# A change to a kernel

A Trainium2 kernel in raw Bass for eight cores. Each change is traced through the code before it is run; then its result is given, and at the end why.

## The inputs

From the reference program:

~~~python
D_MODEL = 1024
BATCH = 8
SEQ = 2048
DEPTH = 2
HEAD_DIM = 64
POOL_GROUPS = 4
POOL_WINDOWS = (2, 4, 8, 16)
POOL_GROUP_DIM = 128
POOL_WIDTH = POOL_GROUPS * POOL_GROUP_DIM
DIFF_HEADS = 4
DIFF_QK = DIFF_HEADS * 2 * HEAD_DIM
DIFF_V_DIM = 2 * HEAD_DIM
DIFF_V = DIFF_HEADS * DIFF_V_DIM
FOX_HEADS = 8
FOX_QK = FOX_HEADS * HEAD_DIM
FOX_V = FOX_HEADS * HEAD_DIM
N_BRANCH = 3
BRANCH_WIDTH = 512
ROT_DIM = HEAD_DIM // 4
ROPE_THETA = 500000.0
Q_BLOCK = 128
PLE_DIM = 256
N_GROUPS = 4
EXPERTS_PER_GROUP = 4
N_EXPERTS = N_GROUPS * EXPERTS_PER_GROUP
TOP_K = 2
D_EXPERT = 256
RMS_EPS = 1e-6
IN_SPLITS = (POOL_WIDTH, DIFF_QK, DIFF_QK, DIFF_V, FOX_QK, FOX_QK, FOX_V, FOX_HEADS, N_BRANCH * D_MODEL)
IN_WIDTH = sum(IN_SPLITS)
def setup_inputs(seed: int = 0) -> dict:
    key = jax.random.key(seed)
    ks = jax.random.split(key, 32)
    f32 = jnp.float32
    L, D = DEPTH, D_MODEL
    def nrm(k, shape, scale):
        return jax.random.normal(k, shape, f32) * scale
    def gain(k, shape):
        return 1.0 + 0.05 * jax.random.normal(k, shape, f32)
    return {
        "x": nrm(ks[0], (BATCH, SEQ, D), 1.0),
        "p": nrm(ks[1], (L, BATCH, SEQ, PLE_DIM), 1.0),
        "positions": jnp.broadcast_to(jnp.arange(SEQ, dtype=jnp.int32), (BATCH, SEQ)),
        "attn_norm_g": gain(ks[2], (L, D)),
        "w_in": nrm(ks[3], (L, D, IN_WIDTH), D ** -0.5),
        "pool_w": nrm(ks[4], (L, POOL_GROUPS, POOL_GROUP_DIM, POOL_GROUP_DIM), POOL_GROUP_DIM ** -0.5),
        "pool_scale": gain(ks[5], (L, POOL_WIDTH)),
        "diff_qn_g": gain(ks[6], (L, HEAD_DIM)),
        "diff_kn_g": gain(ks[7], (L, HEAD_DIM)),
        "diff_lambda": nrm(ks[8], (L, 4, HEAD_DIM), 0.1),
        "diff_subln_g": gain(ks[9], (L, DIFF_V_DIM)),
        "fox_qn_g": gain(ks[10], (L, HEAD_DIM)),
        "fox_kn_g": gain(ks[11], (L, HEAD_DIM)),
        "fox_forget_b": 2.0 + 0.1 * jax.random.normal(ks[12], (L, FOX_HEADS), f32),
        "w_branch": nrm(ks[13], (L, N_BRANCH, BRANCH_WIDTH, D), BRANCH_WIDTH ** -0.5),
        "w_out": nrm(ks[14], (L, D, D), D ** -0.5),
        "ffn_norm_g": gain(ks[15], (L, D)),
        "w_route_group": nrm(ks[16], (L, D, N_GROUPS), D ** -0.5),
        "b_route_group": nrm(ks[17], (L, N_GROUPS), 0.01),
        "w_route_expert": nrm(ks[18], (L, D, N_EXPERTS), D ** -0.5),
        "b_route_expert": nrm(ks[19], (L, N_EXPERTS), 0.01),
        "moe_w_gate": nrm(ks[20], (L, N_EXPERTS, D, D_EXPERT), D ** -0.5),
        "moe_w_up": nrm(ks[21], (L, N_EXPERTS, D, D_EXPERT), D ** -0.5),
        "moe_w_down": nrm(ks[22], (L, N_EXPERTS, D_EXPERT, D), D_EXPERT ** -0.5),
        "ple_norm_g": gain(ks[23], (L, D)),
        "w_ple_gate": nrm(ks[24], (L, D, D), D ** -0.5),
        "w_ple": nrm(ks[25], (L, PLE_DIM, D), PLE_DIM ** -0.5),
    }
~~~

## The kernel

This version passes the check below. Parts that the changes do not touch are left out, as marked.

~~~python
import contextlib
import math
import numpy as np
import concourse.bass as bass
import concourse.mybir as mybir
from concourse.bass_utils import run_bass_kernel_spmd
# ... lines 7 to 12 stand in the diff
S = 2048
D = 1024
NT = 16
NQ = 4
# ... lines 17 to 22 stand in the diff
        self.sem, self.name, self.table, self.n = sem, name, table, 0
    def up(self, *key):
        return self.add(1, key)
    def dma(self, *key):
        return self.add(16, key)
    def add(self, by, key):
# ... lines 29 to 31 left out
    def at(self, *key):
        return self.sem, self.table.get((self.name,) + key, 1) if self.table.get("counting") else self.table[(self.name,) + key]
# ... lines 34 to 40 left out
def emit(nc, NL, layer0, table):
    def din(name, shape, dt=F32):
        return nc.dram_tensor(name, list(shape), dt, kind="ExternalInput").ap()
# ... lines 44 to 59 left out
    ffn_g_d = din("ffn_norm_g", [NL, D])
    wrg_d = din("w_route_group", [NL, D, 4])
# ... lines 62 to 74 stand in the diff
        es.enter_context(nc.allow_non_contiguous_dma(reason="tiny per-layer parameter vectors"))
        def sb(name, shape, dt):
            return es.enter_context(nc.sbuf_tensor(name, list(shape), dt))
        def sig(name):
            return Sig(es.enter_context(nc.semaphore(name)), name, table)
        x_sb = sb("x_sb", [128, NT, D], F32)
        hT = sb("hT", [128, 8, S], BF16)
        wsl = [sb("wsl%d" % i, [128, 4096], BF16) for i in range(2)]
        yT = sb("yT", [128, 12, S], BF16)
        R16 = sb("R16", [128, 8192], BF16)
        PR = sb("PR", [128, 8, 512], BF16)
        TFa = sb("TFa", [128, 4, 512], F32)
        TF = [TFa[:, i, :] for i in range(4)]
        TB = [sb("TB%d" % i, [128, 1024], BF16) for i in range(2)]
        g_bc = TFa[:, 0:2, :].rearrange("p a c -> p (a c)")
        ident_f = sb("ident_f", [128, 128], F32)
        ones_f = sb("ones_f", [128, 128], F32)
        tri_f = sb("tri_f", [128, 128], F32)
        sel_last = sb("sel_last", [128, 128], F32)
        ident_b = sb("ident_b", [128, 128], BF16)
# ... lines 95 to 103 left out
        Gc = sb("Gc", [128, NT, 8], F32)
        Gend = sb("Gend", [128, NT, 8], F32)
# ... lines 106 to 112 stand in the diff
        ic16 = sb("ic16", [128, 4, 16], F32)
        lamt = TFa[:, 3, 0:256]
# ... lines 115 to 118 left out
        TB1f = TB[1][:].bitcast(F32)
        LG = TB1f[:, 0:64].rearrange("p (t c) -> p t c", c=4)
        RP = TB1f[:, 64:128].rearrange("p (t c) -> p t c", c=4)
        RS = TB1f[:, 128:256].rearrange("p (a t) -> p a t", a=8)
        LE = TFa[:, 2, 0:256].rearrange("p (t c) -> p t c", c=16)
# ... lines 124 to 130 stand in the diff
        sn = sb("sn", [128, 48], F32)
        PSa = es.enter_context(nc.psum_tensor("PSa", [128, 8, 512], F32))
        pb = [PSa[:, i, :] for i in range(8)]
        def pbb(i):
            return pb[i].bitcast(BF16)
        R16f = R16[:].bitcast(F32)
# ... lines 137 to 143 left out
        U = [R16f[:, i * 528:(i + 1) * 528] for i in range(3)]
        DB = R16[:, 4096:4608]
        QK = R16[:, 0:4096].rearrange("p (a s) -> p a s", a=2)
        Vu = R16[:, 4096:8192].rearrange("p (t c) -> p t c", t=NT)
# ... lines 148 to 158 stand in the diff
        def tsl(t):
            return slice(t * 128, (t + 1) * 128)
        def qsl(q):
            return slice(q * 512, (q + 1) * 512)
        const_pool, const_dve, rope_dve, rope_act, pos_pe = sig("const_pool"), sig("const_dve"), sig("rope_dve"), sig("rope_act"), sig("pos_pe")
        x_load = [sig("x_load%d" % i) for i in range(4)]
        x_store = [sig("x_store%d" % i) for i in range(4)]
        pos_load, gain_load, qkg_load, ffb_load = sig("pos_load"), sig("gain_load"), [sig("qkg_load%d" % i) for i in range(2)], sig("ffb_load")
# ... lines 167 to 173 stand in the diff
        fz_mm, z_dve, z_act, zsum_mm, G_dve, Gsel_mm = (sig(n) for n in ("fz_mm", "z_dve", "z_act", "zsum_mm", "G_dve", "Gsel_mm"))
        pu_mm, pu_halo, pu_act, pu_sum, pu_diff, pw_mm, pw_act = (sig(n) for n in ("pu_mm", "pu_halo", "pu_act", "pu_sum", "pu_diff", "pw_mm", "pw_act"))
        qkv_mm, qk_sq, qk_sum, qk_rs, qk_norm, qk_gain, qk_cast, qk_rot, qk_tp, qk_copy, v_copy, bias_dve = (
            sig(n) for n in ("qkv_mm", "qk_sq", "qk_sum", "qk_rs", "qk_norm", "qk_gain", "qk_cast", "qk_rot", "qk_tp", "qk_copy", "v_copy", "bias_dve"))
# ... lines 178 to 186 stand in the diff
        LAST = {q: 2 * (q + 1) * (q + 2) - 1 for q in range(NQ)}
        def br_no(half, dc, n, q):
            return ((half * 4 + dc) * 3 + n) * 4 + q
        slot_order = []
        slot_end = []
        for li_ in range(NL):
            slot_order.append(("pool", li_))
            slot_end.append((pu_mm, (li_, 15)))
            for u_ in UNITS:
                slot_order.append(("unit", li_, u_))
                slot_end.append((qkv_mm, (li_, u_, 3)))
# ... lines 198 to 206 stand in the diff
        slot_no = {k: i for i, k in enumerate(slot_order)}
        def slot_free(e, *use):
            n = slot_no[use]
            if n >= 2:
                s, key = slot_end[n - 2]
                e.wait_ge(*s.at(*key))
        def w_view(use, a, n):
            return wsl[slot_no[use] % 2][:, 0:n].rearrange("p (k c) -> p k c", k=a)
        def x_final(e, li, n, t):
            if n == 0 and li == 0:
                e.wait_ge(*x_load[t // 4].at())
            elif n == 0:
                e.wait_ge(*x_ple.at(li - 1, t, 1))
# ... lines 220 to 226 stand in the diff
            e.dma_start(out=g_bc, in_=norm_g[n][li].partition_broadcast(128)).then_inc(*gain_load.dma(li, n))
        def norm_act(e, li, n):
# ... lines 229 to 240 left out
        def norm_dve(e, li, n):
            for t in range(NT):
                e.wait_ge(*sq_done.at(li, n, t))
                e.tensor_reduce(sn[:, t:t + 1], TB[t % 2][:], AX.X, ALU.add).then_inc(*sum_done.up(li, n, t))
            e.wait_ge(*root_done.at(li, n))
            e.reciprocal(sn[:, 32:48], sn[:, 16:32]).then_inc(*rinv_done.up(li, n))
# ... lines 247 to 252 stand in the diff
        def norm_pe(e, li, n):
            for t in range(NT):
# ... lines 255 to 262 stand in the diff
            for i, (qg, kg) in enumerate(((dqg_d, dkg_d), (fqg_d, fkg_d))):
                e.dma_start(out=qkg[i][:, 0:64], in_=qg[li].partition_broadcast(128)).then_inc(*qkg_load[i].dma(li, 0))
                e.dma_start(out=qkg[i][:, 64:128], in_=qg[li].partition_broadcast(128)).then_inc(*qkg_load[i].dma(li, 1))
                e.dma_start(out=qkg[i][:, 128:192], in_=kg[li].partition_broadcast(128)).then_inc(*qkg_load[i].dma(li, 2))
# ... lines 267 to 345 left out
        def pooling_pe(e, li):
            use = ("pool", li)
            wv = w_view(use, 8, 4096)
            e.wait_ge(*wsl_load[slot_no[use] % 2].at(use))
            e.wait_ge(*poolw_load.at(li))
            for it in range(16):
# ... lines 352 to 354 left out
                for k in range(8):
                    ins = e.matmul(pb[4 + it % 2], wv[:, k, g * 128:(g + 1) * 128], hT[:, k, qsl(q)], start=(k == 0), stop=(k == 7))
                ins.then_inc(*pu_mm.up(li, it))
                e.wait_ge(*pu_diff.at(li, it))
                if it:
                    e.wait_ge(*pw_act.at(li, it - 1))
# ... lines 361 to 366 stand in the diff
                if it:
                    e.wait_ge(*pu_diff.at(li, it - 1))
                    e.wait_ge(*pu_halo.at(li, it - 1, 1))
                e.copy(U[0][:, 16:528], pb[4 + it % 2]).then_inc(*pu_act.up(li, it))
                e.wait_ge(*pw_mm.at(li, it))
                e.activation(yT[:, g, qsl(q)], pb[6], AF.Copy, scale=pools[:, g:g + 1]).then_inc(*pw_act.up(li, it))
        def pooling_dve(e, li):
# ... lines 374 to 378 left out
            for it in range(16):
# ... lines 380 to 383 left out
                src, sh = U[0], 1
                for step in range(g + 1):
# ... lines 386 to 388 left out
                    src, sh = dst, 2 * sh
# ... lines 390 to 398 left out
        def unit_pool(e, li, u):
# ... lines 400 to 403 left out
            wv = w_view(use, 8, 3072)
            sem = wsl_load[slot_no[use] % 2]
            slot_free(e, *use)
# ... lines 407 to 412 stand in the diff
            return PR[:, 0:2, :].rearrange("p a c -> p (a c)"), PRf[:, 1024:2048], PRf[:, 512:1024], 48
# ... lines 414 to 416 left out
        def proj_mm(e, li, u, tg):
            wv = w_view(("unit", li, u), 8, 3072)
# ... lines 419 to 747 left out
        def branch_dve(e, li):
            for half in range(2):
# ... lines 750 to 769 left out
                for t in range(NT):
                    for cg in range(2):
                        e.wait_ge(*out_mm.at(li, half, t, cg))
                        e.tensor_tensor(x_sb[:, t, cg * 512:(cg + 1) * 512], x_sb[:, t, cg * 512:(cg + 1) * 512], pb[4 + (2 * t + cg) % 4], ALU.add).then_inc(*x_out.up(li, half, t, cg))
# ... lines 774 to 783 stand in the diff
            e.dma_start(out=b_r[:, 0:4], in_=brg_d[li].partition_broadcast(128)).then_inc(*br_load.dma(li, 0))
            e.dma_start(out=b_r[:, 4:20], in_=bre_d[li].partition_broadcast(128)).then_inc(*br_load.dma(li))
        def route_pe(e, li):
            e.wait_ge(*wr_load.at(li))
            e.wait_ge(*hT_done.at(li, 1, NT - 1))
            for t in range(NT):
# ... lines 790 to 800 stand in the diff
            e.wait_ge(*r_dve.at(li, "de"))
            e.activation(RA, RA, AF.Exp).then_inc(*r_act.up(li, 1))
        def route_dve(e, li):
            def bc4(ap):
                return ap.unsqueeze(2).to_broadcast([128, NT, 4])
# ... lines 806 to 810 left out
            e.tensor_tensor(LG, pl[:, :, 0:4], b_r[:, 0:4].unsqueeze(1).to_broadcast([128, NT, 4]), ALU.add).then_inc(*r_dve.up(li, "lg"))
            e.tensor_tensor(LE, pl[:, :, 4:20], b_r[:, 4:20].unsqueeze(1).to_broadcast([128, NT, 16]), ALU.add).then_inc(*r_dve.up(li, "le"))
            e.wait_ge(*r_dve.at(li, "le"))
            e.tensor_reduce(gmax, LG, AX.X, ALU.max).then_inc(*r_dve.up(li, "gmax"))
# ... lines 815 to 824 stand in the diff
            e.wait_ge(*r_dve.at(li, "lsel"))
            e.tensor_reduce(m1, LE, AX.X, ALU.max).then_inc(*r_dve.up(li, "m1"))
            e.wait_ge(*r_dve.at(li, "m1"))
# ... lines 828 to 831 left out
            e.tensor_reduce(m2, RB, AX.X, ALU.max).then_inc(*r_dve.up(li, "m2"))
# ... lines 833 to 838 left out
            e.tensor_reduce(wsum, RA, AX.X, ALU.add).then_inc(*r_dve.up(li, "wsum"))
            e.wait_ge(*r_dve.at(li, "wsum"))
            e.tensor_tensor(coef, wsum, gsum, ALU.mult).then_inc(*r_dve.up(li, "den"))
            e.wait_ge(*r_dve.at(li, "den"))
# ... lines 843 to 939 stand in the diff
                if t >= 2:
                    e.wait_ge(*pt_act.at(li, t - 2))
                for k in range(2):
                    ins = e.transpose(pbb(2 + t % 2)[:, k * 128:(k + 1) * 128], PB[:, t, k * 128:(k + 1) * 128], ident_b[:])
# ... lines 944 to 947 left out
            for cg in range(2):
                use = ("ple", li, cg)
                wv = w_view(use, 8, 4096)
                e.wait_ge(*wsl_load[slot_no[use] % 2].at(use))
                for t in range(NT):
# ... lines 953 to 956 left out
                    for k in range(8):
                        ins = e.matmul(pb[ba], hT[:, k, tsl(t)], wv[:, k, :], start=(k == 0), stop=(k == 7))
# ... lines 959 to 984 left out
        def const_of_pool(e):
# ... lines 986 to 992 left out
            e.affine_select(sel_last[:], ones_f[:], [[0, 128]], ALU.is_equal, 0.0, base=-127, channel_multiplier=1).then_inc(*const_pool.up(1))
# ... lines 994 to 999 stand in the diff
            e.wait_ge(*const_pool.at(2))
            for g in range(4):
# ... lines 1002 to 1007 stand in the diff
            e.tensor_copy(post[:], pb[0][:, 0:NT]).then_inc(*rope_dve.up("post"))
# ... lines 1009 to 1070 left out
        def _(e):
            const_of_dve(e)
            for li in range(NL):
# ... lines 1074 to 1078 left out
                    unit_dve(e, li, u)
                branch_dve(e, li)
# ... lines 1081 to 1086 stand in the diff
        def _(e):
            const_of_pool(e)
            for li in range(NL):
                params_pool(e, li)
                pooling_pool(e, li)
                for u in UNITS:
                    unit_pool(e, li, u)
# ... lines 1094 to 1099 stand in the diff
        def _(e):
# ... lines 1101 to 1111 stand in the diff
                e.dma_start(out=ov[:, 4 * i:4 * i + 4, :], in_=x_sb[:, 4 * i:4 * i + 4, :]).then_inc(*x_store[i].dma())
            for i in range(4):
# ... lines 1114 to 1120 stand in the diff
    key = (NL, layer0)
    if key not in _CACHE:
        _CACHE[key] = build_program(NL, layer0)
    return _CACHE[key]
def _run(xin, inputs, layers):
    NL = len(layers)
    l0 = layers[0]
    nc = _prog(NL, l0)
    shared = {}
    for n in W_NAMES:
        a = np.asarray(inputs[n], dtype=np.float32)[l0:l0 + NL]
# ... lines 1132 to 1137 stand in the diff
    for b in range(8):
        m = dict(shared)
# ... lines 1140 to 1152 left out
~~~

## The check

Each version is built for the chip and then run in the instruction-level simulator with its race detector on. The run must end, and the outputs must be finite and agree with the reference within bounds. A version can fail by a data race, a semaphore race, a deadlock, NaN or inf, wrong values, a read of memory that it has not written, or a refusal by the build. The simulator fills memory that was never written with NaN and refuses most reads of bytes that still belong to an earlier tile.

## Change 1, to the kernel above

~~~diff
--- before.py
+++ after.py
@@ -7,6 +7,7 @@
 F32 = mybir.dt.float32
 BF16 = mybir.dt.bfloat16
 I32 = mybir.dt.int32
+U32 = mybir.dt.uint32
 AF = mybir.ActivationFunctionType
 ALU = mybir.AluOpType
 AX = mybir.AxisListType
@@ -17,6 +18,8 @@
 INW = 6664
 EPS = 1e-6
 BIG = 30000.0
+NJ = 7
+HC = 1032
 O_POOL, O_DQ, O_DK, O_DV, O_FQ, O_FK, O_FV, O_FZ, O_GZ = 0, 512, 1024, 1536, 2048, 2560, 3072, 3584, 3592
 class Sig:
     def __init__(self, sem, name, table):
@@ -62,13 +65,16 @@
     brg_d = din("b_route_group", [NL, 4])
     wre_d = din("w_route_expert", [NL, D, 16])
     bre_d = din("b_route_expert", [NL, 16])
-    mg_d = din("moe_w_gate", [NL, 16, D, 256])
-    mu_d = din("moe_w_up", [NL, 16, D, 256])
-    md_d = din("moe_w_down", [NL, 16, 256, D])
+    wgu_d = din("moe_w_gu", [NL, 2048, 4096])
+    wdn_d = din("moe_w_dn", [NL, 2048, 2048])
     ple_g_d = din("ple_norm_g", [NL, D])
     wpg_d = din("w_ple_gate", [NL, D, D])
     wp_d = din("w_ple", [NL, 256, D])
     out_d = nc.dram_tensor("out", [S, D], F32, kind="ExternalOutput").ap()
+    wgu_s = [nc.dram_tensor("wgu_s%d" % i, [2048, 4096], BF16).ap() for i in range(NL)]
+    wdn_s = [nc.dram_tensor("wdn_s%d" % i, [2048, 2048], BF16).ap() for i in range(NL)]
+    h_s = nc.dram_tensor("h_s", [NJ * 512, HC // 2], F32).ap()
+    y_s = nc.dram_tensor("y_s", [NJ * 512, D], F32).ap()
     norm_g = (attn_g_d, ffn_g_d, ple_g_d)
     es = contextlib.ExitStack()
     with es:
@@ -106,7 +112,7 @@
         zz2 = TFa[:, 2, 0:128]
         zz = zz2.rearrange("p (t c) -> p t c", c=8)
         carry = TFa[:, 2, 128:256].rearrange("p (t c) -> p t c", c=8)
-        biasu = sb("biasu", [128, 2, NT, NT], F32)
+        biasu = sb("biasu", [128, 2, NT, 8], F32)
         wfz = sb("wfz", [128, 8, 8], BF16)
         poolw = sb("poolw", [128, 4, 128], BF16)
         pools = sb("pools", [128, 4], F32)
@@ -124,7 +130,19 @@
         RA = TFa[:, 2, 256:512].rearrange("p (t c) -> p t c", c=16)
         RB = TFa[:, 3, 0:256].rearrange("p (t c) -> p t c", c=16)
         comb = TFa[:, 3, 256:512].rearrange("p (t c) -> p t c", c=16)
-        gmax, gsum, m1, m2, wsum, coef = (RS[:, i, :] for i in range(6))
+        OH = TB1f[:, 256:320].rearrange("p (t c) -> p t c", c=4)
+        PX = [TB1f[:, 320 + 96 * i:416 + 96 * i].rearrange("p (t c) -> p t c", c=4) for i in range(2)]
+        kc = sb("kc", [128, 48], F32)
+        tie_w, thr, tile_row, wbase = kc[:, 0:4], kc[:, 4:8], kc[:, 8:15], kc[:, 16:20]
+        lower = kc[:, 20:36].rearrange("p (a b) -> p a b", a=4)
+        rt = sb("rt", [128, 64], F32)
+        rt44 = rt[:, 0:16].rearrange("p (a b) -> p a b", a=4)
+        ntile, gbase, gend = rt[:, 16:20], rt[:, 20:24], rt[:, 24:28]
+        rt73 = rt[:, 28:49].rearrange("p (a b) -> p a b", a=NJ)
+        tgrp, rpos = rt[:, 49:56], sb("rpos", [128, NT], F32)
+        pos_u = sb("pos_u", [128, NT], U32)
+        widx = sb("widx", [128, NJ, 4], U32)
+        gmax, gsum, m1, m2, wsum, coef, rmx = (RS[:, i, :] for i in range(7))
         halo = sb("halo", [128, 16], F32)
         post = sb("post", [128, NT], F32)
         invf = sb("invf", [128, 8], F32)
@@ -148,11 +166,22 @@
         M4 = R16[:].rearrange("p (c s) -> p c s", c=4)
         PRf = PR[:].rearrange("p a c -> p (a c)").bitcast(F32)
         WO = PR[:].rearrange("p a c -> p (a c)").rearrange("p (c d) -> p c d", c=4)
-        combT = R16f[0:16, 0:2048]
-        selE = R16f[0:16, 2048:4096].rearrange("p (e m) -> p e m", e=16)
         yTf = yT[:].rearrange("p a s -> p (a s)")
-        ACT4 = yTf[:, 0:16384].rearrange("p (c s) -> p c s", c=8)
-        WD = yTf[:, 16384:24576].rearrange("p (e f d) -> p e f d", e=4, f=2)
+        yTff = yTf.bitcast(F32)
+        hrow = yTf[:, 0:NT * HC].rearrange("p (t c) -> p t c", c=HC)
+        hrow_f = yTff[:, 0:NT * HC // 2].rearrange("p (t c) -> p t c", c=HC // 2)
+        hcomb = hrow_f[:, :, 512:516]
+        hTs = [yTf[:, 4096 * i:4096 * (i + 1)].rearrange("p (k s) -> p k s", k=8) for i in range(2)]
+        ACT4 = [yTf[:, 8192 + 4096 * i:8192 + 4096 * (i + 1)].rearrange("p (c s) -> p c s", c=8) for i in range(2)]
+        hs = yTf[:, 16512:16512 + 4 * HC].rearrange("p (t c) -> p t c", c=HC)
+        hs_f = yTff[:, 8256:8256 + 2 * HC].rearrange("p (t c) -> p t c", c=HC // 2)
+        hs_comb = hs_f[:, :, 512:516]
+        combT = yTff[0:4, 10320:10832]
+        YS = [PRf[:, 0:1024], PRf[:, 1024:2048], yTff[:, 10832:11856]]
+        yg = [yTff[:, 1024 * i:1024 * (i + 1)] for i in range(8)]
+        hTf = hT[:].rearrange("p k s -> p (k s)")
+        GU = [w[:].rearrange("p (k c) -> p k c", k=8) for w in wsl] + [hTf[:, 4096 * i:4096 * (i + 1)].rearrange("p (k c) -> p k c", k=8) for i in range(4)]
+        WD = [R16[:, 2048 * i:2048 * (i + 1)].rearrange("p (f d) -> p f d", f=2) for i in range(4)]
         PB = R16[:, 0:4096].rearrange("p (t c) -> p t c", t=NT)
         PT = R16[:, 4096:8192].rearrange("p (k s) -> p k s", k=2)
         WP = PR[:].rearrange("p a c -> p (a c)")[:, 0:2048].rearrange("p (k d) -> p k d", k=2)
@@ -167,7 +196,10 @@
         lam_load, subg_load, pools_load = sig("lam_load"), sig("subg_load"), sig("pools_load")
         poolw_load, wfz_load = sig("poolw_load"), sig("wfz_load")
         wsl_load = [sig("wsl_load%d" % i) for i in range(2)]
-        wo_load, wr_load, br_load, wd_load = sig("wo_load"), sig("wr_load"), sig("br_load"), [sig("wd_load%d" % i) for i in range(4)]
+        wo_load, wr_load, br_load = sig("wo_load"), sig("wr_load"), sig("br_load")
+        gu_load, wd_load = [sig("gu_load%d" % i) for i in range(6)], [sig("wd_load%d" % i) for i in range(4)]
+        conv, zero_store, h_scat, hs_load = sig("conv"), sig("zero_store"), sig("h_scat"), sig("hs_load")
+        y_store, yg_load = [sig("y_store%d" % i) for i in range(3)], [sig("yg_load%d" % i) for i in range(8)]
         pe_in_load, wp_load = sig("pe_in_load"), sig("wp_load")
         sq_done, sum_done, root_done, rinv_done, hn_done, htp_done, hT_done = (sig(n) for n in ("sq_done", "sum_done", "root_done", "rinv_done", "hn_done", "htp_done", "hT_done"))
         lam_dve, lam_act = sig("lam_dve"), sig("lam_act")
@@ -178,9 +210,10 @@
         s_mm, e_act, mask_dve, av_mm = sig("s_mm"), sig("e_act"), sig("mask_dve"), sig("av_mm")
         l_act, o_dve, d_dve, d_sq, d_mm, d_act, y_dve = (sig(n) for n in ("l_act", "o_dve", "d_dve", "d_sq", "d_mm", "d_act", "y_dve"))
         gate_mm, br_mm, gate_act, br_dve, out_mm, x_out = (sig(n) for n in ("gate_mm", "br_mm", "gate_act", "br_dve", "out_mm", "x_out"))
-        r_mm, r_dve, r_act, ct_mm, ct_dve, sel_pool = (sig(n) for n in ("r_mm", "r_dve", "r_act", "ct_mm", "ct_dve", "sel_pool"))
-        cb_mm, cb_act, eg_mm, eu_mm, eg_act, eu_dve, ea_dve, ed_mm, x_moe = (
-            sig(n) for n in ("cb_mm", "cb_act", "eg_mm", "eu_mm", "eg_act", "eu_dve", "ea_dve", "ed_mm", "x_moe"))
+        r_mm, r_dve, r_act, rank_mm = (sig(n) for n in ("r_mm", "r_dve", "r_act", "rank_mm"))
+        cb_mm, cb_act, eg_mm, eu_mm, eg_act, eu_dve, ea_dve, ed_mm, y_ev, x_moe = (
+            sig(n) for n in ("cb_mm", "cb_act", "eg_mm", "eu_mm", "eg_act", "eu_dve", "ea_dve", "ed_mm", "y_ev", "x_moe"))
+        hs_tp, hs_copy, ct_mm, ct_act = sig("hs_tp"), sig("hs_copy"), sig("ct_mm"), sig("ct_act")
         pt_mm, pt_act, lg_mm, lp_mm, lg_act, lp_dve, x_ple = (sig(n) for n in ("pt_mm", "pt_act", "lg_mm", "lp_mm", "lg_act", "lp_dve", "x_ple"))
         UNITS = range(8)
         STEPS = [(q, kb) for q in range(NQ) for kb in range(4 * (q + 1))]
@@ -198,9 +231,6 @@
             for b_ in range(24):
                 slot_order.append(("branch", li_, b_))
                 slot_end.append((br_mm, (li_, 4 * b_ + 3)))
-            for ex_ in range(16):
-                slot_order.append(("expert", li_, ex_))
-                slot_end.append((eu_mm, (li_, ex_, 3, 1)))
             for cg_ in range(2):
                 slot_order.append(("ple", li_, cg_))
                 slot_end.append((lg_mm, (li_, cg_, 15)))
@@ -220,7 +250,7 @@
             elif n == 1:
                 e.wait_ge(*x_out.at(li, 1, t, 1))
             else:
-                e.wait_ge(*x_moe.at(li, 3, t, 1))
+                e.wait_ge(*x_moe.at(li, t))
         def norm_sp(e, li, n):
             if n or li:
                 x_final(e, li, n, NT - 1)
@@ -247,6 +277,9 @@
             e.wait_ge(*rinv_done.at(li, n))
             e.wait_ge(*gain_load.at(li, n))
             for t in range(NT):
+                if n == 1:
+                    e.scalar_tensor_tensor(hrow[:, t, 0:D], x_sb[:, t, :], sn[:, 32 + t:33 + t], g_bc, ALU.mult, ALU.mult).then_inc(*hn_done.up(li, n, t))
+                    continue
                 if t >= 2:
                     e.wait_ge(*htp_done.at(li, n, t - 2))
                 e.scalar_tensor_tensor(TB[t % 2][:], x_sb[:, t, :], sn[:, 32 + t:33 + t], g_bc, ALU.mult, ALU.mult).then_inc(*hn_done.up(li, n, t))
@@ -255,8 +288,9 @@
                 e.wait_ge(*hn_done.at(li, n, t))
                 if t >= 2:
                     e.wait_ge(*hT_done.at(li, n, t - 2))
+                src = hrow[:, t, :] if n == 1 else TB[t % 2]
                 for k in range(8):
-                    ins = e.transpose(pbb(t % 2)[:, k * 128:(k + 1) * 128], TB[t % 2][:, k * 128:(k + 1) * 128], ident_b[:])
+                    ins = e.transpose(pbb(t % 2)[:, k * 128:(k + 1) * 128], src[:, k * 128:(k + 1) * 128], ident_b[:])
                 ins.then_inc(*htp_done.up(li, n, t))
         def params_sp(e, li):
             e.wait_ge(*rinv_done.at(li, 0))
@@ -361,6 +395,8 @@
                 e.matmul(pb[6], poolw[:, g, :], DB[:, 0:512], start=True, stop=True).then_inc(*pw_mm.up(li, it))
         def pooling_act(e, li):
             e.wait_ge(*pools_load.at(li))
+            if li == 0:
+                e.wait_ge(*zero_store.at())
             for it in range(16):
                 g, q = divmod(it, NQ)
                 e.wait_ge(*pu_mm.at(li, it))
@@ -407,6 +443,9 @@
             e.dma_start(out=wv[:, :, 0:128], in_=w_in_v[:, :, oq + j * 128:oq + (j + 1) * 128]).then_inc(*sem.dma(use, 0))
             e.dma_start(out=wv[:, :, 128:256], in_=w_in_v[:, :, ok + j * 128:ok + (j + 1) * 128]).then_inc(*sem.dma(use, 1))
             e.dma_start(out=wv[:, :, 256:384], in_=w_in_v[:, :, ov + j * 128:ov + (j + 1) * 128]).then_inc(*sem.dma(use))
+            rows = slice(256 * u, 256 * (u + 1))
+            e.dma_start(out=wgu_s[li][rows], in_=wgu_d[li, rows]).then_inc(*conv.dma(li, u, 0))
+            e.dma_start(out=wdn_s[li][rows], in_=wdn_d[li, rows]).then_inc(*conv.dma(li, u, 1))
         def qk_scratch(tg):
             if tg % 2 == 0:
                 return TFa[:, 0, :].bitcast(BF16), TFa[:, 2:4, :].rearrange("p a c -> p (a c)"), TFa[:, 1, :], 0
@@ -774,10 +813,6 @@
         def route_pool(e, li):
             e.dma_start(out=w_r[:, :, 0:4], in_=wrg_d[li].rearrange("(k p) c -> p k c", p=128)).then_inc(*wr_load.dma(li, 0))
             e.dma_start(out=w_r[:, :, 4:20], in_=wre_d[li].rearrange("(k p) c -> p k c", p=128)).then_inc(*wr_load.dma(li))
-            e.wait_ge(*out_mm.at(li, 1, NT - 1, 1))
-            e.memset(R16f[0:16, 2048:4096], 1.0).then_inc(*sel_pool.up(li, 0))
-            e.wait_ge(*sel_pool.at(li, 0))
-            e.affine_select(R16f[0:16, 2048:4096], R16f[0:16, 2048:4096], [[-1, 16], [0, 128]], ALU.is_equal, 0.0, base=0, channel_multiplier=1).then_inc(*sel_pool.up(li, 1))
         def route_sp(e, li):
             if li:
                 e.wait_ge(*rinv_done.at(li, 1))
@@ -790,11 +825,9 @@
                 for k in range(8):
                     ins = e.matmul(pb[0][:, t * 20:(t + 1) * 20], hT[:, k, tsl(t)], w_r[:, k, :], start=(k == 0), stop=(k == 7))
             ins.then_inc(*r_mm.up(li))
-            e.wait_ge(*r_dve.at(li, "comb"))
-            for t in range(NT):
-                ins = e.transpose(pb[1 + t // 4][0:16, (t % 4) * 128:(t % 4 + 1) * 128], comb[:, t, :], ident_f[:])
-                if t % 4 == 3:
-                    ins.then_inc(*ct_mm.up(li, t // 4))
+            e.wait_ge(*r_dve.at(li, "onehot"))
+            e.matmul(pb[1][:, 0:64], tri_f[:], OH.rearrange("p t c -> p (t c)"), start=True, stop=True)
+            e.matmul(pb[1][:, 64:128], ones_f[:], OH.rearrange("p t c -> p (t c)"), start=True, stop=True).then_inc(*rank_mm.up(li))
         def route_act(e, li):
             e.wait_ge(*r_dve.at(li, "dg"))
             e.activation(RA[:, :, 0:4], RA[:, :, 0:4], AF.Exp).then_inc(*r_act.up(li, 0))
@@ -815,10 +848,18 @@
             e.wait_ge(*r_dve.at(li, "gmax"))
             e.tensor_tensor(RA[:, :, 0:4], LG, bc4(gmax), ALU.subtract).then_inc(*r_dve.up(li, "dg"))
             e.tensor_tensor(RP, LG, bc4(gmax), ALU.is_ge).then_inc(*r_dve.up(li, "gsel"))
+            e.memset(TB1f[:, 320:512], 0.0).then_inc(*r_dve.up(li, "pad"))
+            e.wait_ge(*r_dve.at(li, "gsel"))
+            e.tensor_tensor(OH, RP, tie_w.unsqueeze(1).to_broadcast([128, NT, 4]), ALU.mult).then_inc(*r_dve.up(li, "tie"))
+            e.wait_ge(*r_dve.at(li, "tie"))
+            e.tensor_reduce(rmx, OH, AX.X, ALU.max).then_inc(*r_dve.up(li, "first"))
+            e.wait_ge(*r_dve.at(li, "first"))
+            e.tensor_tensor(OH, OH, bc4(rmx), ALU.is_equal).then_inc(*r_dve.up(li, "onehot"))
             e.wait_ge(*r_act.at(li, 0))
             e.tensor_reduce(gsum, RA[:, :, 0:4], AX.X, ALU.add).then_inc(*r_dve.up(li, "gsum"))
             e.wait_ge(*r_dve.at(li, "gsum"))
-            e.tensor_scalar(RP, RP, 1.0, BIG, ALU.subtract, ALU.mult).then_inc(*r_dve.up(li, "gbias"))
+            e.wait_ge(*r_dve.at(li, "onehot"))
+            e.tensor_scalar(RP, OH, 1.0, BIG, ALU.subtract, ALU.mult).then_inc(*r_dve.up(li, "gbias"))
             e.wait_ge(*r_dve.at(li, "gbias"))
             e.tensor_tensor(LE.rearrange("p t (g x) -> p (t g) x", g=4), LE.rearrange("p t (g x) -> p (t g) x", g=4),
                             RP.rearrange("p t g -> p (t g)").unsqueeze(2).to_broadcast([128, NT * 4, 4]), ALU.add).then_inc(*r_dve.up(li, "lsel"))
@@ -843,97 +884,175 @@
             e.reciprocal(coef, coef).then_inc(*r_dve.up(li, "coef"))
             e.wait_ge(*r_dve.at(li, "coef"))
             e.tensor_tensor(comb, RA, bc16(coef), ALU.mult).then_inc(*r_dve.up(li, "comb"))
+            e.wait_ge(*r_dve.at(li, "comb"))
+            e.tensor_reduce(hcomb, comb.rearrange("p t (g x) -> p t x g", g=4), AX.X, ALU.add).then_inc(*r_dve.up(li, "hcomb"))
+            rank = pb[1][:, 0:64].rearrange("p (t c) -> p t c", c=4)
+            total = pb[1][:, 64:128].rearrange("p (t c) -> p t c", c=4)
+            e.wait_ge(*rank_mm.at(li))
+            e.tensor_copy(PX[0][:, 8:24, :], total).then_inc(*r_dve.up(li, "scan", 0))
             for i in range(4):
-                e.wait_ge(*ct_mm.at(li, i))
-                e.tensor_copy(combT[:, qsl(i)], pb[1 + i][0:16, :]).then_inc(*ct_dve.up(li, i))
+                e.wait_ge(*r_dve.at(li, "scan", i))
+                e.tensor_tensor(PX[1 - i % 2][:, 8:24, :], PX[i % 2][:, 8:24, :], PX[i % 2][:, 8 - 2 ** i:24 - 2 ** i, :], ALU.add).then_inc(*r_dve.up(li, "scan", i + 1))
+            e.wait_ge(*r_dve.at(li, "scan", 4))
+            upto = PX[0][:, 8:24, :]
+            e.tensor_tensor(rt44, PX[0][:, 23, :].unsqueeze(2).to_broadcast([128, 4, 4]), thr.unsqueeze(1).to_broadcast([128, 4, 4]), ALU.is_gt).then_inc(*r_dve.up(li, "full"))
+            e.wait_ge(*r_dve.at(li, "full"))
+            e.tensor_reduce(ntile, rt44, AX.X, ALU.add).then_inc(*r_dve.up(li, "ntile"))
+            e.tensor_tensor(upto, upto, total, ALU.subtract).then_inc(*r_dve.up(li, "before"))
+            e.wait_ge(*r_dve.at(li, "before"))
+            e.tensor_tensor(rt44, lower, ntile.unsqueeze(1).to_broadcast([128, 4, 4]), ALU.mult).then_inc(*r_dve.up(li, "below"))
+            e.tensor_tensor(upto, upto, rank, ALU.add).then_inc(*r_dve.up(li, "rank"))
+            e.wait_ge(*r_dve.at(li, "rank"))
+            e.tensor_reduce(gbase, rt44, AX.X, ALU.add).then_inc(*r_dve.up(li, "gbase"))
+            e.wait_ge(*r_dve.at(li, "gbase"))
+            e.tensor_tensor(upto, upto, gbase.unsqueeze(1).to_broadcast([128, NT, 4]), ALU.add).then_inc(*r_dve.up(li, "row"))
+            e.scalar_tensor_tensor(gend, ntile, 512.0, gbase, ALU.mult, ALU.add).then_inc(*r_dve.up(li, "gend"))
+            e.wait_ge(*r_dve.at(li, "gend"))
+            e.tensor_tensor(upto, upto, OH, ALU.mult).then_inc(*r_dve.up(li, "own"))
+            e.tensor_tensor(rt73, tile_row.unsqueeze(2).to_broadcast([128, NJ, 3]), gend[:, 0:3].unsqueeze(1).to_broadcast([128, NJ, 3]), ALU.is_ge).then_inc(*r_dve.up(li, "past"))
+            e.wait_ge(*r_dve.at(li, "past"))
+            e.tensor_reduce(rpos[:], upto, AX.X, ALU.add).then_inc(*r_dve.up(li, "rpos"))
+            e.tensor_reduce(tgrp, rt73, AX.X, ALU.add).then_inc(*r_dve.up(li, "tgrp"))
+            e.wait_ge(*r_dve.at(li, "tgrp"))
+            e.tensor_scalar(pos_u[:], rpos[:], -1.0, None, ALU.add).then_inc(*r_dve.up(li, "pos"))
+            e.scalar_tensor_tensor(widx[:], tgrp.unsqueeze(2).to_broadcast([128, NJ, 4]), 512.0, wbase.unsqueeze(1).to_broadcast([128, NJ, 4]), ALU.mult, ALU.add).then_inc(*r_dve.up(li, "widx"))
         def expert_pool(e, li):
-            for ex in range(16):
-                use = ("expert", li, ex)
-                wv = w_view(use, 8, 4096)
-                sem = wsl_load[slot_no[use] % 2]
-                slot_free(e, *use)
-                e.dma_start(out=wv[:, :, 0:256], in_=mg_d[li, ex].rearrange("(k p) f -> p k f", p=128)).then_inc(*sem.dma(use, 0))
-                e.dma_start(out=wv[:, :, 256:512], in_=mu_d[li, ex].rearrange("(k p) f -> p k f", p=128)).then_inc(*sem.dma(use))
-                if ex >= 4:
-                    e.wait_ge(*ed_mm.at(li, ex // 4 - 1, NT - 1, 1))
-                e.dma_start(out=WD[:, ex % 4], in_=md_d[li, ex].rearrange("(f p) d -> p f d", p=128)).then_inc(*wd_load[ex % 4].dma(li, ex // 4))
+            if li == 0:
+                e.wait_ge(*zero_store.at())
+            e.wait_ge(*r_dve.at(li, "widx"))
+            for t in range(NT):
+                e.indirect_dma_start(out=h_s, out_offset=bass.IndirectOffsetOnAxis(ap=pos_u[:, t:t + 1], axis=0), in_=hrow_f[:, t, :], in_offset=None).then_inc(*h_scat.dma(li, t))
+            e.wait_ge(*r_mm.at(li))
+            e.wait_ge(*conv.at(li, 7, 1))
+            for n in range(4 * NJ):
+                j, e4 = divmod(n, 4)
+                if n >= 6:
+                    e.wait_ge(*eu_mm.at(li, n - 6, 1))
+                e.indirect_dma_start(out=GU[n % 6].rearrange("p k c -> p (k c)"), out_offset=None, in_=wgu_s[li], in_offset=bass.IndirectOffsetOnAxis(ap=widx[:, j, e4:e4 + 1], axis=0)).then_inc(*gu_load[n % 6].dma(li, n))
+                if n >= 4:
+                    e.wait_ge(*ed_mm.at(li, j - 1, 3, 1))
+                e.indirect_dma_start(out=WD[e4].rearrange("p f d -> p (f d)"), out_offset=None, in_=wdn_s[li], in_offset=bass.IndirectOffsetOnAxis(ap=widx[:, j, e4:e4 + 1], axis=0)).then_inc(*wd_load[e4].dma(li, j))
+        def expert_sp(e, li):
+            e.wait_ge(*h_scat.at(li, NT - 1))
+            for j in range(NJ):
+                if j == 0:
+                    e.dma_start(out=hs_f, in_=h_s[0:512].rearrange("(t p) c -> p t c", p=128)).then_inc(*hs_load.dma(li, 0))
+                if j + 1 < NJ:
+                    e.wait_ge(*ct_mm.at(li, j))
+                    e.dma_start(out=hs_f, in_=h_s[512 * (j + 1):512 * (j + 2)].rearrange("(t p) c -> p t c", p=128)).then_inc(*hs_load.dma(li, j + 1))
+                for tt in range(4):
+                    ix = 4 * j + tt
+                    e.wait_ge(*y_ev.at(li, j, tt, 1))
+                    e.dma_start(out=y_s[512 * j + 128 * tt:512 * j + 128 * (tt + 1)], in_=YS[ix % 3]).then_inc(*y_store[ix % 3].dma(li, ix))
+        def sorted_pe(e, li, j):
+            e.wait_ge(*hs_load.at(li, j))
+            if j >= 2:
+                e.wait_ge(*y_ev.at(li, j - 2, 3, 1))
+            for tt in range(4):
+                if tt >= 2:
+                    e.wait_ge(*hs_copy.at(li, j, tt - 2))
+                for k in range(8):
+                    ins = e.transpose(pbb(4 + tt % 2)[:, k * 128:(k + 1) * 128], hs[:, tt, k * 128:(k + 1) * 128], ident_b[:])
+                ins.then_inc(*hs_tp.up(li, j, tt))
+            for tt in range(4):
+                ins = e.transpose(pb[6][0:4, tt * 128:(tt + 1) * 128], hs_comb[:, tt, :], ident_f[:])
+            ins.then_inc(*ct_mm.up(li, j))
+        def sorted_act(e, li, j):
+            for tt in range(4):
+                e.wait_ge(*hs_tp.at(li, j, tt))
+                e.copy(hTs[j % 2][:, :, tt * 128:(tt + 1) * 128], pbb(4 + tt % 2).rearrange("p (k c) -> p k c", k=8)).then_inc(*hs_copy.up(li, j, tt))
+            e.wait_ge(*ct_mm.at(li, j))
+            e.copy(combT, pb[6][0:4, :]).then_inc(*ct_act.up(li, j))
         def expert_pe(e, li):
-            e.wait_ge(*sel_pool.at(li, 1))
-            e.wait_ge(*ct_dve.at(li, 3))
-            for ex in range(16):
-                use = ("expert", li, ex)
-                wv = w_view(use, 8, 4096)
-                e.wait_ge(*wsl_load[slot_no[use] % 2].at(use))
-                for q in range(NQ):
-                    n = 4 * ex + q
+            sorted_pe(e, li, 0)
+            for j in range(NJ):
+                e.wait_ge(*ct_act.at(li, j))
+                for e4 in range(4):
+                    n = 4 * j + e4
+                    wv = GU[n % 6]
+                    e.wait_ge(*gu_load[n % 6].at(li, n))
                     if n:
                         e.wait_ge(*cb_act.at(li, n - 1))
-                    e.matmul(pb[7], selE[:, ex, :], combT[:, qsl(q)], start=True, stop=True).then_inc(*cb_mm.up(li, n))
+                    e.matmul(pb[7], ident_f[0:4, e4:e4 + 1].to_broadcast([4, 128]), combT, start=True, stop=True).then_inc(*cb_mm.up(li, n))
                     for fc in range(2):
                         if n:
                             e.wait_ge(*eg_act.at(li, n - 1, fc))
                         for k in range(8):
-                            ins = e.matmul(pb[2 * fc], wv[:, k, fc * 128:(fc + 1) * 128], hT[:, k, qsl(q)], start=(k == 0), stop=(k == 7))
+                            ins = e.matmul(pb[2 * fc], wv[:, k, fc * 128:(fc + 1) * 128], hTs[j % 2][:, k, :], start=(k == 0), stop=(k == 7))
                         ins.then_inc(*eg_mm.up(li, n, fc))
                         if n:
                             e.wait_ge(*eu_dve.at(li, n - 1, fc))
                         for k in range(8):
-                            ins = e.matmul(pb[2 * fc + 1], wv[:, k, 256 + fc * 128:256 + (fc + 1) * 128], hT[:, k, qsl(q)], start=(k == 0), stop=(k == 7))
-                        ins.then_inc(*eu_mm.up(li, ex, q, fc))
-                if ex % 4 < 3:
-                    continue
-                g4 = ex // 4
+                            ins = e.matmul(pb[2 * fc + 1], wv[:, k, 256 + fc * 128:256 + (fc + 1) * 128], hTs[j % 2][:, k, :], start=(k == 0), stop=(k == 7))
+                        ins.then_inc(*eu_mm.up(li, n, fc))
+                if j + 1 < NJ:
+                    sorted_pe(e, li, j + 1)
                 for e4 in range(4):
-                    e.wait_ge(*wd_load[e4].at(li, g4))
-                for t in range(NT):
-                    if t % 4 == 0:
-                        e.wait_ge(*ea_dve.at(li, 4 * ex + t // 4, 1))
+                    e.wait_ge(*wd_load[e4].at(li, j))
+                e.wait_ge(*ea_dve.at(li, 4 * j + 3, 1))
+                for tt in range(4):
                     for cg in range(2):
-                        ix = 2 * t + cg
+                        ix = 2 * tt + cg
                         if ix >= 3:
-                            e.wait_ge(*x_moe.at(li, g4, (ix - 3) // 2, (ix - 3) % 2))
-                        elif g4:
-                            e.wait_ge(*x_moe.at(li, g4 - 1, NT - 1, 1))
+                            e.wait_ge(*y_ev.at(li, j, (ix - 3) // 2, (ix - 3) % 2))
+                        elif j + 1 < NJ:
+                            e.wait_ge(*(hs_copy.at(li, j + 1, 2 + ix) if ix < 2 else ct_act.at(li, j + 1)))
+                        elif ix == 0:
+                            e.wait_ge(*y_ev.at(li, j - 1, 3, 1))
                         for c in range(8):
-                            ins = e.matmul(pb[4 + ix % 3], ACT4[:, c, tsl(t)], WD[:, c // 2, c % 2, cg * 512:(cg + 1) * 512], start=(c == 0), stop=(c == 7))
-                        ins.then_inc(*ed_mm.up(li, g4, t, cg))
+                            ins = e.matmul(pb[4 + ix % 3], ACT4[j % 2][:, c, tt * 128:(tt + 1) * 128], WD[c // 2][:, c % 2, cg * 512:(cg + 1) * 512], start=(c == 0), stop=(c == 7))
+                        ins.then_inc(*ed_mm.up(li, j, tt, cg))
         def expert_act(e, li):
-            for n in range(64):
-                e.wait_ge(*cb_mm.at(li, n))
-                if n:
-                    e.wait_ge(*ea_dve.at(li, n - 1, 1))
-                e.copy(TF[3], pb[7]).then_inc(*cb_act.up(li, n))
-                for fc in range(2):
-                    e.wait_ge(*eg_mm.at(li, n, fc))
-                    e.activation(TF[fc], pb[2 * fc], AF.Silu).then_inc(*eg_act.up(li, n, fc))
+            sorted_act(e, li, 0)
+            for j in range(NJ):
+                for e4 in range(4):
+                    n = 4 * j + e4
+                    e.wait_ge(*cb_mm.at(li, n))
+                    if n:
+                        e.wait_ge(*ea_dve.at(li, n - 1, 1))
+                    e.copy(TF[3], pb[7]).then_inc(*cb_act.up(li, n))
+                    for fc in range(2):
+                        e.wait_ge(*eg_mm.at(li, n, fc))
+                        e.activation(TF[fc], pb[2 * fc], AF.Silu).then_inc(*eg_act.up(li, n, fc))
+                if j + 1 < NJ:
+                    sorted_act(e, li, j + 1)
         def expert_dve(e, li):
-            for ex in range(16):
-                g4, e4 = divmod(ex, 4)
-                if e4 == 0 and g4:
-                    pass
-                for q in range(NQ):
-                    n = 4 * ex + q
+            for j in range(NJ):
+                for e4 in range(4):
+                    n = 4 * j + e4
                     for fc in range(2):
                         e.wait_ge(*eg_act.at(li, n, fc))
-                        e.wait_ge(*eu_mm.at(li, ex, q, fc))
+                        e.wait_ge(*eu_mm.at(li, n, fc))
                         e.tensor_tensor(TF[fc], TF[fc], pb[2 * fc + 1], ALU.mult).then_inc(*eu_dve.up(li, n, fc))
                         e.wait_ge(*eu_dve.at(li, n, fc))
                         e.wait_ge(*cb_act.at(li, n))
-                        e.tensor_tensor(ACT4[:, e4 * 2 + fc, qsl(q)], TF[fc], TF[3], ALU.mult).then_inc(*ea_dve.up(li, n, fc))
-                if e4 < 3:
-                    continue
-                for t in range(NT):
+                        e.tensor_tensor(ACT4[j % 2][:, e4 * 2 + fc, :], TF[fc], TF[3], ALU.mult).then_inc(*ea_dve.up(li, n, fc))
+                for tt in range(4):
+                    ix = 4 * j + tt
+                    if ix >= 3:
+                        e.wait_ge(*y_store[ix % 3].at(li, ix - 3))
                     for cg in range(2):
-                        e.wait_ge(*ed_mm.at(li, g4, t, cg))
-                        e.tensor_tensor(x_sb[:, t, cg * 512:(cg + 1) * 512], x_sb[:, t, cg * 512:(cg + 1) * 512], pb[4 + (2 * t + cg) % 3], ALU.add).then_inc(*x_moe.up(li, g4, t, cg))
+                        e.wait_ge(*ed_mm.at(li, j, tt, cg))
+                        e.tensor_copy(YS[ix % 3][:, cg * 512:(cg + 1) * 512], pb[4 + (2 * tt + cg) % 3]).then_inc(*y_ev.up(li, j, tt, cg))
+        def combine_pool(e, li):
+            e.wait_ge(*eu_mm.at(li, 25, 1))
+            for cg in range(2):
+                use = ("ple", li, cg)
+                e.dma_start(out=w_view(use, 8, 4096), in_=wpg_d[li].rearrange("(k p) c -> p k c", p=128)[:, :, cg * 512:(cg + 1) * 512]).then_inc(*wsl_load[slot_no[use] % 2].dma(use))
+            for i in range(3):
+                e.wait_ge(*y_store[(4 * NJ - 1 - i) % 3].at(li, 4 * NJ - 1 - i))
+            for t in range(NT):
+                if t >= 8:
+                    e.wait_ge(*x_moe.at(li, t - 8))
+                e.indirect_dma_start(out=yg[t % 8], out_offset=None, in_=y_s, in_offset=bass.IndirectOffsetOnAxis(ap=pos_u[:, t:t + 1], axis=0)).then_inc(*yg_load[t % 8].dma(li, t))
+        def combine_dve(e, li):
+            for t in range(NT):
+                e.wait_ge(*yg_load[t % 8].at(li, t))
+                e.tensor_tensor(x_sb[:, t, :], x_sb[:, t, :], yg[t % 8], ALU.add).then_inc(*x_moe.up(li, t))
         def ple_pool(e, li):
-            e.wait_ge(*ed_mm.at(li, 3, NT - 1, 1))
+            e.wait_ge(*ed_mm.at(li, NJ - 1, 3, 1))
             e.dma_start(out=PB, in_=p_d[li].rearrange("(t p) c -> p t c", p=128)).then_inc(*pe_in_load.dma(li))
             e.dma_start(out=WP, in_=wp_d[li].rearrange("(k p) d -> p k d", p=128)).then_inc(*wp_load.dma(li))
-            for cg in range(2):
-                use = ("ple", li, cg)
-                slot_free(e, *use)
-                e.dma_start(out=w_view(use, 8, 4096), in_=wpg_d[li].rearrange("(k p) c -> p k c", p=128)[:, :, cg * 512:(cg + 1) * 512]).then_inc(*wsl_load[slot_no[use] % 2].dma(use))
         def ple_pe(e, li):
             e.wait_ge(*pe_in_load.at(li))
             for t in range(NT):
@@ -994,6 +1113,12 @@
             e.wait_ge(*const_pool.at(1))
             e.tensor_copy(ident_b[:], ident_f[:])
             e.tensor_copy(tri_b[:], tri_f[:])
+            e.iota(tie_w, [[-1, 4]], base=4, channel_multiplier=0, allow_small_or_imprecise_dtypes=True)
+            e.iota(thr, [[512, 4]], base=0, channel_multiplier=0, allow_small_or_imprecise_dtypes=True)
+            e.iota(tile_row, [[512, NJ]], base=0, channel_multiplier=0, allow_small_or_imprecise_dtypes=True)
+            e.iota(wbase, [[128, 4]], base=0, channel_multiplier=1, allow_small_or_imprecise_dtypes=True)
+            e.iota(lower, [[1, 4], [-1, 4]], base=0, channel_multiplier=0, allow_small_or_imprecise_dtypes=True)
+            e.memset(hrow[:, 0, :], 0.0)
             e.iota(ic16[:], [[0, 4], [1, 16]], base=1, channel_multiplier=0, allow_small_or_imprecise_dtypes=True)
             e.iota(invf[:], [[1, 8]], base=0, channel_multiplier=0, allow_small_or_imprecise_dtypes=True).then_inc(*const_pool.up(2))
         def const_of_dve(e):
@@ -1002,6 +1127,7 @@
                 e.tensor_scalar(ic16[:, g, :], ic16[:, g, :], float(2 ** (g + 1)), None, ALU.min).then_inc(*const_dve.up(g))
             e.wait_ge(*const_dve.at(3))
             e.reciprocal(ic16[:], ic16[:]).then_inc(*const_dve.up(4))
+            e.tensor_scalar(lower, lower, 0.0, 512.0, ALU.is_gt, ALU.mult).then_inc(*const_dve.up(5))
             e.wait_ge(*pos_load.at())
             e.tensor_copy(posf, posi).then_inc(*rope_dve.up("posf"))
             e.wait_ge(*pos_pe.at())
@@ -1081,6 +1207,7 @@
                 norm_dve(e, li, 1)
                 route_dve(e, li)
                 expert_dve(e, li)
+                combine_dve(e, li)
                 norm_dve(e, li, 2)
                 ple_dve(e, li)
         @block.gpsimd
@@ -1094,6 +1221,7 @@
                 branch_pool(e, li)
                 route_pool(e, li)
                 expert_pool(e, li)
+                combine_pool(e, li)
                 ple_pool(e, li)
             e.wait_ge(*wsl_load[slot_no[("ple", NL - 1, 1)] % 2].at(("ple", NL - 1, 1)))
         @block.sync
@@ -1101,11 +1229,14 @@
             for i in range(4):
                 e.dma_start(out=x_sb[:, 4 * i:4 * i + 4, :], in_=xv[:, 4 * i:4 * i + 4, :]).then_inc(*x_load[i].dma())
             e.dma_start(out=posi, in_=pos_d).then_inc(*pos_load.dma())
+            e.wait_ge(*const_pool.at(2))
+            e.dma_start(out=h_s.rearrange("(j p) c -> p j c", p=128), in_=hrow_f[:, 0:1, :].to_broadcast([128, 4 * NJ, HC // 2])).then_inc(*zero_store.dma())
             for li in range(NL):
                 norm_sp(e, li, 0)
                 params_sp(e, li)
                 norm_sp(e, li, 1)
                 route_sp(e, li)
+                expert_sp(e, li)
                 norm_sp(e, li, 2)
             for i in range(4):
                 e.wait_ge(*x_ple.at(NL - 1, 4 * i + 3, 1))
@@ -1114,7 +1245,7 @@
                 e.wait_ge(*x_store[i].at())
 W_NAMES = ["attn_norm_g", "w_in", "pool_w", "pool_scale", "diff_qn_g", "diff_kn_g", "diff_lambda", "diff_subln_g",
            "fox_qn_g", "fox_kn_g", "fox_forget_b", "w_branch", "w_out", "ffn_norm_g", "w_route_group", "b_route_group",
-           "w_route_expert", "b_route_expert", "moe_w_gate", "moe_w_up", "moe_w_down", "ple_norm_g", "w_ple_gate", "w_ple"]
+           "w_route_expert", "b_route_expert", "ple_norm_g", "w_ple_gate", "w_ple"]
 _CACHE = {}
 FUSED = True
 def _prog(NL, layer0):
@@ -1132,6 +1263,10 @@
         if n == "diff_lambda":
             a = a.reshape(NL, 256)
         shared[n] = np.ascontiguousarray(a)
+    gu = [np.asarray(inputs[n], dtype=np.float32)[l0:l0 + NL].reshape(NL, 16, 8, 128, 256).transpose(0, 1, 3, 2, 4) for n in ("moe_w_gate", "moe_w_up")]
+    shared["moe_w_gu"] = np.ascontiguousarray(np.concatenate(gu, axis=-1).reshape(NL, 2048, 4096))
+    dn = np.asarray(inputs["moe_w_down"], dtype=np.float32)[l0:l0 + NL].reshape(NL, 16, 2, 128, D).transpose(0, 1, 3, 2, 4)
+    shared["moe_w_dn"] = np.ascontiguousarray(dn.reshape(NL, 2048, 2048))
     p = np.asarray(inputs["p"], dtype=np.float32)
     pos = np.asarray(inputs["positions"], dtype=np.int32)
     in_maps = []
~~~

### Trace

1. Hunks in diff order.
- Constants `U32`, `NJ = 7`, `HC = 1032`.
- DRAM: host-packed `moe_w_gu`, `moe_w_dn`; scratch `wgu_s`, `wdn_s` (bf16), `h_s` [3584, 516], `y_s` [3584, 1024].
- `biasu` last dim 16 to 8; new `kc`, `rt`, `rpos`, `pos_u`, `widx`; views `OH`, `PX` in TB[1].
- yT views `hrow`, `hTs`, `ACT4`, `hs`, `combT`, `YS[2]`, `yg`; `GU` over wsl and hT; `WD` over R16.
- Semaphores; expert entries leave `slot_order`; `x_moe` is per t.
- Norm 1 writes `hrow`; `zero_store` wait in pooling; 16 `conv` DMAs per layer.
- Routing: one-hot, rank matmuls, scan, indices. Experts: scatter, 7 sorted tiles, weight gathers, combine. Constants, block order and host packing follow.

2. Space and layout. `biasu` falls from 2048 to 1024 bytes; 192+256+64+64+112 = 688 are added, so the sum shrinks. Does any reader index `biasu` at 8 or more? Its writers and readers are left out; nothing printed shows one. In yT as fp32 (12288): `hrow` 0..8256, `hTs` 0..4096, `ACT4` 4096..8192, `hs` 8256..10320, `combT` 10320..10832, `YS[2]` 10832..11856. All fit. TB1f: `OH` 256..320, `PX` 320..416 and 416..512 of 512. Fits.

3. Zero fill. Pool memsets `hrow[:, 0, :]` (1032 bf16 = 516 fp32) before the iota carrying `const_pool` 2; SP waits for it and writes 28 x 128 = 3584 rows. Can a yT writer overtake this DMA? `pooling_act` waits `zero_store.at()` before its copies, and DVE unit writers follow `pu_act`. The layer 0 scatter also waits on it. In layer 1 padding rows hold layer 0 rows: finite, and never gathered.

4. Norm 1. `hrow[:, t, 0:D]` has a slot per t, so dropping the `htp_done` wait is sound. Earlier yT readers are branch matmuls, which precede `x_out`. PE waits `hn_done` before transposing.

5. Group choice. `tie_w` = 4,3,2,1; `RP * tie_w`, row max, `is_equal` gives exactly one group. Each dependent DVE step has a wait: "gsel", "tie", "first". "pad" comes before "tie" on the in-order DVE counter, so the memset is done before the scan. PE waits "onehot", and `hT_done` 15 frees pb[1] beforehand. Two start=True matmuls share pb[1]: the Trainium skill's PSUM page says first_mm clears bits over the bank, not data, and the first product is already complete. It survives.

6. Scan. Shifts 1, 2, 4, 8 read from 7, 6, 4, 0; pads 0..8 are zero in both copies. i=3 writes PX[0], the buffer read as `upto`. Then `upto - total + rank + gbase`, masked by OH, summed, minus 1. This needs `tri_f` to make an inclusive prefix; its construction is left out, but its name and the G cumulative sum agree with that.

7. Tiles. `thr` = 0, 512, 1024, 1536 with `is_gt` is ceil(count/512). Four counts summing to 2048 give at most 7 tiles, so NJ is enough. `lower` is 512 where a > b, giving the group base. A count of 2048 in one group gives 4 tiles. `tgrp` counts ended groups 0..2, at most 3; a spare tile uses group 3, in bounds. `widx` = 512*tgrp + 128*e + p, at most 2047. The host transposes make row ex*128+p hold k then c: consistent. `lower`'s DVE write is covered by many later DVE waits.

8. In-place hazards. `rt44` is rewritten after waiting "before", later than "ntile". "rank" covers "below"; "gend" covers "row"; "past" covers "own"; "tgrp" covers "rpos". Each tensor_tensor has one PSUM input at most.

9. Scatter and sorted load. Pool waits "widx", after "hcomb". Sixteen scatters share `h_scat`, but SP waits only for the layer's full total. `hs_load` j+1 waits `ct_mm(j)`, the last read of `hs`. `hTs`, overlaying `hrow`, is written after `hs_tp`, hence after every scatter landed.

10. Weight loads. GU[0..1] last served branch matmuls and GU[2..5] is hT; `r_mm` follows both on PE. R16's last readers are out matmuls, also earlier. n=6 waits `eu_mm(0,1)`; n=4 waits `ed_mm(0,3,1)` before WD; n=27 waits `eu_mm(21,1)` and `ed_mm(5,3,1)`. `conv.at(li, 7, 1)` is the layer's whole total, so no partial count is met.

11. Is there a cycle? Tile 0 needs GU 0..3 and WD 0..3, issued before Pool stops at `ed_mm(0)`. `sorted_pe(1)` needs hs load 1, issued by SP on `ct_mm(0)` before its y_ev waits. Then downs, y_ev, stores, and GU 5 onward. For j=1, SP has passed j=0's y_ev before load 2, and PE asks for that load only after tile 1 gates. DVE's ix=3 waits store 0, already issued by then. The chain advances; j=6 needs no next tile.

12. PSUM. `sorted_pe(j)` uses pb 4, 5, 6 after `y_ev(j-2,3,1)`; for j=1 `ct_act(0)` was waited for. Downs ix 0, 1, 2 wait `hs_copy(j+1,2)`, `hs_copy(j+1,3)`, `ct_act(j+1)`, matching banks 4, 5, 6. At j=6, ix 0 waits `y_ev(5,3,1)`. pb[7] is guarded by `cb_act`, pb 0..3 by `eg_act` and `eu_dve`.

13. Operands. `ident_f[0:4, e4:e4+1]` broadcast to [4,128] selects `combT` row e4, both fp32 at partition 0. N=512 is one bank. The SBUF page wants dim 0 to step one row, and it does; step 0 lies in the free dim. The conv DMAs cast on Pool, as the DMA page requires; the scatter copies fp32 to fp32.

14. ACT4 and YS. ACT4[j%2] is rewritten two tiles later, after `ed_mm(j-2)`, since DVE evicted those results. YS[ix%3] waits `y_store` ix-3, so each store semaphore has one DMA in flight. PR's WO reads are over.

15. Combine. wsl slots end at GU n=24 and 25; `eu_mm(li,25,1)` covers both. Slots per layer are 1+8+24+2 = 35, so ple uses 33 and 34, and pool of layer 1 is 35, freed by `lg_mm` of 33. The last three stores 27, 26, 25 cover all three semaphores, therefore every y_s row and every ACT4 read before `yg` overwrites it. `yg` reuse waits `x_moe(t-8)`. WP and PB loads follow on Pool after these waits.

16. Layer turn. `pos_u` is rewritten after DVE waited all `yg_load`; yT is rewritten in layer 1 after x_ple; `g_bc` loads after `x_moe(li,15)`. Added semaphores number about two dozen; the printed names stay under the 256 on the core, of which some are reserved.

17. No fault appears in the printed lines. The riskiest access is the overlay of `yg` and `hTs` on `hrow`/`ACT4`, closed by the `y_store` and `h_scat` totals. What remains open is the halved `biasu`, whose indices are left out. The forecast is a pass.

Verdict before the run: it passes the check (chance of passing: 77 in 100).

### Result

The version passed the check. It also gave the right result on a Trainium2 chip.

## Why change 1 passed

A near version produced NaN or inf:

~~~text
NonfiniteError: yT has 2 nan elements, 0.0015140503875968993%
~~~

From that version to this one:

~~~diff
--- before.py
+++ after.py
@@ -74,5 +74,5 @@
     wgu_s = [nc.dram_tensor("wgu_s%d" % i, [2048, 4096], BF16).ap() for i in range(NL)]
     wdn_s = [nc.dram_tensor("wdn_s%d" % i, [2048, 2048], BF16).ap() for i in range(NL)]
-    h_s = nc.dram_tensor("h_s", [NJ * 512, HC], BF16).ap()
+    h_s = nc.dram_tensor("h_s", [NJ * 512, HC // 2], F32).ap()
     y_s = nc.dram_tensor("y_s", [NJ * 512, D], F32).ap()
     norm_g = (attn_g_d, ffn_g_d, ple_g_d)
@@ -170,9 +170,11 @@
         yTff = yTf.bitcast(F32)
         hrow = yTf[:, 0:NT * HC].rearrange("p (t c) -> p t c", c=HC)
-        hcomb = yTff[:, 0:NT * HC // 2].rearrange("p (t c) -> p t c", c=HC // 2)[:, :, 512:516]
+        hrow_f = yTff[:, 0:NT * HC // 2].rearrange("p (t c) -> p t c", c=HC // 2)
+        hcomb = hrow_f[:, :, 512:516]
         hTs = [yTf[:, 4096 * i:4096 * (i + 1)].rearrange("p (k s) -> p k s", k=8) for i in range(2)]
         ACT4 = [yTf[:, 8192 + 4096 * i:8192 + 4096 * (i + 1)].rearrange("p (c s) -> p c s", c=8) for i in range(2)]
         hs = yTf[:, 16512:16512 + 4 * HC].rearrange("p (t c) -> p t c", c=HC)
-        hs_comb = yTff[:, 8256:8256 + 2 * HC].rearrange("p (t c) -> p t c", c=HC // 2)[:, :, 512:516]
+        hs_f = yTff[:, 8256:8256 + 2 * HC].rearrange("p (t c) -> p t c", c=HC // 2)
+        hs_comb = hs_f[:, :, 512:516]
         combT = yTff[0:4, 10320:10832]
         YS = [PRf[:, 0:1024], PRf[:, 1024:2048], yTff[:, 10832:11856]]
@@ -920,5 +922,5 @@
             e.wait_ge(*r_dve.at(li, "widx"))
             for t in range(NT):
-                e.indirect_dma_start(out=h_s, out_offset=bass.IndirectOffsetOnAxis(ap=pos_u[:, t:t + 1], axis=0), in_=hrow[:, t, :], in_offset=None).then_inc(*h_scat.dma(li, t))
+                e.indirect_dma_start(out=h_s, out_offset=bass.IndirectOffsetOnAxis(ap=pos_u[:, t:t + 1], axis=0), in_=hrow_f[:, t, :], in_offset=None).then_inc(*h_scat.dma(li, t))
             e.wait_ge(*r_mm.at(li))
             e.wait_ge(*conv.at(li, 7, 1))
@@ -935,8 +937,8 @@
             for j in range(NJ):
                 if j == 0:
-                    e.dma_start(out=hs, in_=h_s[0:512].rearrange("(t p) c -> p t c", p=128)).then_inc(*hs_load.dma(li, 0))
+                    e.dma_start(out=hs_f, in_=h_s[0:512].rearrange("(t p) c -> p t c", p=128)).then_inc(*hs_load.dma(li, 0))
                 if j + 1 < NJ:
                     e.wait_ge(*ct_mm.at(li, j))
-                    e.dma_start(out=hs, in_=h_s[512 * (j + 1):512 * (j + 2)].rearrange("(t p) c -> p t c", p=128)).then_inc(*hs_load.dma(li, j + 1))
+                    e.dma_start(out=hs_f, in_=h_s[512 * (j + 1):512 * (j + 2)].rearrange("(t p) c -> p t c", p=128)).then_inc(*hs_load.dma(li, j + 1))
                 for tt in range(4):
                     ix = 4 * j + tt
@@ -1229,5 +1231,5 @@
             e.dma_start(out=posi, in_=pos_d).then_inc(*pos_load.dma())
             e.wait_ge(*const_pool.at(2))
-            e.dma_start(out=h_s.rearrange("(j p) c -> p j c", p=128), in_=hrow[:, 0:1, :].to_broadcast([128, 4 * NJ, HC])).then_inc(*zero_store.dma())
+            e.dma_start(out=h_s.rearrange("(j p) c -> p j c", p=128), in_=hrow_f[:, 0:1, :].to_broadcast([128, 4 * NJ, HC // 2])).then_inc(*zero_store.dma())
             for li in range(NL):
                 norm_sp(e, li, 0)
~~~

The riskiest place is a row that mixes types. `hrow` holds 1024 bf16 activations followed by four fp32 coefficients, written through `hcomb = hrow_f[:, :, 512:516]`. The scatter reads the row as fp32: `in_=hrow_f[:, t, :]`. The coefficients then appear as the finite floats they are, and each pair of finite activations forms an fp32 whose exponent lies in the upper bf16, so it is finite too.

The near version scattered `hrow[:, t, :]` as bf16. Each coefficient was then seen as two bf16 halves, and a low half is arbitrary mantissa bits that can spell a NaN. The message fits one such read: 2 of 128 x 1032 = 132096 elements is 0.00151405%. The `hs` load covers four times as many elements, and the zero store reads only zeros, so among the transfers that differ only the scatter fits.

The rule is inferred from the message and the repair: the finite test reads a DMA's operand in the dtype of the view through which it is read. Source and destination were both bf16, so by the DMA page's definition there was no cast; a chip would likely move the same bytes unharmed (not run).

The trace in hindsight. The forecast was right, but its reasons did not reach the decisive point: step 13 noted only "the scatter copies fp32 to fp32" and did not ask how mixed bf16 and fp32 bytes read in either dtype; step 17 named the buffer overlay as riskiest instead.
Step 11 is false in "already issued by then": nothing orders SP's issue of store 0 before DVE reaches its wait. DVE simply waits, and SP's path to that store needs only `ct_mm(0)` and `y_ev(0,0,1)`, both earlier, so no cycle forms.
Steps 2, 3 and 6 rested partly on left-out lines: `biasu` readers, unit writers, and the build of `tri_f`. The pass settles all three for the tested inputs. Step 3 is also too broad in "In layer 1 padding rows hold layer 0 rows": a row that layer 0 did not fill still holds the zeros of the zero store, which are finite too.

To carry over. When a change packs bf16 and fp32 values into one row and moves it by DMA, check which dtype each transfer declares: fp32 bytes viewed as bf16 can spell NaN and trip a finite check even when the bytes are copied intact.
